# A change to a kernel

A Trainium2 kernel in raw Bass. Each change is traced through the code before it is run; then its result is given, and at the end why.

## The inputs

From the reference program:

~~~python
D_MODEL = 1024
BATCH = 1
SEQ = 256
DEPTH = 2
PLE_DIM = 256
EPS = 1e-6
CHUNK = 64
ROPE_THETA = 10000.0
RET_HEADS = 4
RET_DK = 128
RET_DV = 256
RET_QK = RET_HEADS * RET_DK
RET_V = RET_HEADS * RET_DV
GDN_HEADS = 8
GDN_DK = 128
GDN_DV = 128
GDN_QK = GDN_HEADS * GDN_DK
GDN_V = GDN_HEADS * GDN_DV
GDN_CONV_DIM = 2 * GDN_QK + GDN_V
CONV_WIDTH = 4
D_FF = 2816
N_EXPERTS = 8
TOP_K = 2
D_FF_EXPERT = 1408
N_DENSE = (DEPTH + 1) // 2
N_MOE = DEPTH // 2
OFF_RQ = RET_QK
OFF_RK = OFF_RQ + RET_QK
OFF_RV = OFF_RK + RET_V
OFF_RG = OFF_RV + RET_V
OFF_GQKV = OFF_RG + GDN_CONV_DIM
OFF_GZ = OFF_GQKV + GDN_V
OFF_GA = OFF_GZ + GDN_HEADS
OFF_GB = OFF_GA + GDN_HEADS
OFF_MG_RET = OFF_GB + D_MODEL
D_IN = OFF_MG_RET + D_MODEL
SPLIT_IDX = (OFF_RQ, OFF_RK, OFF_RV, OFF_RG, OFF_GQKV, OFF_GZ, OFF_GA, OFF_GB, OFF_MG_RET)
D_FF_2 = 4 * D_MODEL
NEG_BIG = -1e30
M_HEADS = 4
M_DIM = D_MODEL // 16
M_WIDTH = M_HEADS * M_DIM
M_CONV = 4
M_CHUNK = 128
A_HEADS = 4
Q_BLOCK = 128
def setup_inputs(seed=0):
    out = dict(first_inputs(seed))
    for name, value in second_inputs(seed + 1).items():
        if name != "x":
            out[name + "_2"] = value
    return out
def setup_inputs(seed=0):
    import zlib
    import numpy as np
    out = dict(_drawn_inputs(seed))
    spreads = {}
    factors = {'norm_ple': 8.0,
     'mlstm_norm_g_2': 8.0,
     'diff_q_norm_g_2': 5.569,
     'diff_k_norm_g_2': 5.584,
     'diff_subln_g_2': 4.465,
     'hgrn_lb_param_2': 2.857,
     'hgrn_norm_g_2': 8.0,
     'norm2_g_2': 2.724}
    for name, (base, spread) in spreads.items():
        noise = np.random.default_rng([zlib.crc32(name.encode()), seed]).standard_normal(out[name].shape)
        drawn = base * np.exp(spread * noise) if base else spread * noise
        out[name] = __import__('jax').numpy.asarray(drawn.astype(out[name].dtype))
    for name, factor in factors.items():
        out[name] = (out[name] * factor).astype(out[name].dtype)
    return out
~~~

## The kernel

This version passes the check below. Parts that the changes do not touch are left out, as marked.

~~~python
from contextlib import ExitStack, nullcontext
from itertools import accumulate
import numpy as np
from concourse import bass, mybir
ALU = mybir.AluOpType
ACT = mybir.ActivationFunctionType
AX = mybir.AxisListType
F32 = mybir.dt.float32
F32R = mybir.dt.float32r
I32 = mybir.dt.int32
U8 = mybir.dt.uint8
MUL, ADD, SUB, MAX, MIN = ALU.mult, ALU.add, ALU.subtract, ALU.max, ALU.min
P = 128
T = 256
EPS = 1e-6
CH = 1024
NRAW = 5
# ... lines 18 to 23 stand in the diff
ALL = slice(None)
DOUBLE = ("n1", 0)
ADDED = (("mix", 0), ("ffn", 0))
# ... lines 27 to 38 left out
    cols, at = {}, 0
# ... lines 40 to 54 left out
    cols, at = {}, 0
# ... lines 56 to 62 left out
def const_values():
# ... lines 64 to 66 left out
        at, k = cols[name]
# ... lines 68 to 78 left out
    lg = np.log1p(-np.exp2(-5.0 - np.arange(4)))
# ... lines 80 to 109 left out
SPEC_A = [("S", 1024), ("VN", 1024), ("qkv", 6144), ("rg", 2048), ("gz", 2048), ("mrg", 2048),
          ("GB", 2048), ("D", 1024), ("AT", 1024), ("QKD", 1024), ("X", 1024), ("XT", 1024),
          ("Y", 1024), ("rows", 512), ("cols", 72)]
SPEC_B = [("pa", 1024), ("mqk", 1024), ("mv", 1024), ("mo", 512), ("mix", 2048), ("aq", 1024), ("ak", 1024),
          ("av", 1024), ("hqk", 1024), ("hE", 1024), ("hv", 1024), ("hg", 512), ("hB", 512), ("ST", 2048),
          ("E", 4 * 384), ("STa", 2 * 384), ("rows", 1280), ("QK", 2048), ("cols", 128),
# ... lines 116 to 123 stand in the diff
def pick(pair, *ix):
    return tuple(x[ix] for x in pair)
def wide(ap, n, k):
    return ap.unsqueeze(1).broadcast_to([P, k, n])
class Signal:
    def __init__(self, steps, name):
        self.steps, self.name, self.n = steps, name, 0
        self.sem = steps.sem(name)
# ... lines 132 to 139 left out
    @property
    def last(self):
# ... lines 142 to 147 stand in the diff
        pieces = old.pieces if old else []
        sizes = [x[3] * x[5] for x in pieces]
        self.split_at = [i for i, n in enumerate(sizes) if n >= CH // 2]
        self.split_no = {i: j for j, i in enumerate(self.split_at)}
        self.offset = [0, *accumulate(n * P for n in sizes)]
        self.sems, self.at, self.slots, self.before, self.pieces, self.marks = {}, {}, {}, {}, [], {}
        self.raw = self.raw_slots(pieces, old.marks["branch"] + AHEAD) if old else []
    @staticmethod
    def raw_slots(pieces, first):
        experts = [i for i, x in enumerate(pieces) if x[0].startswith("exp_")]
# ... lines 158 to 165 left out
    def sem(self, name):
        if self.nc is None:
            return None
        if name not in self.sems:
            self.sems[name] = self.ctx.enter_context(self.nc.semaphore("s_" + name))
        return self.sems[name]
    def when(self, *key):
        if self.old is None:
            return None, 0
        name, n = self.old.at[key]
        return self.sem(name), n
# ... lines 177 to 182 left out
    def landed(self, i):
        if self.old is None:
            return None, 0
        j, turn, _ = self.raw[i]
        return self.sem(f"raw{j}"), 16 * turn
class Ring:
    def __init__(self, steps, pool, slots):
        self.steps, self.pool, self.own, self.n = steps, pool, slots, 0
# ... lines 191 to 206 left out
class Memory:
    def __init__(self, nc, ctx, drams):
        def sb(name, n, dt=F32):
            return ctx.enter_context(nc.sbuf_tensor(name, [P, n], dt))[:, :]
        self.stream, self.small, self.const, self.xT, self.pT, self.blocks, self.out = drams
# ... lines 212 to 219 stand in the diff
        self.eps, self.flag = sb("eps", 4), sb("flag", 1, I32)
        with nc.sbuf_tensor("arena", [P, ARENA], F32) as t:
            self.AR = t[:, :]
        self.ARr = sb("arena_r", ARENA, F32R)
        self.ps = ctx.enter_context(nc.psum_tensor("ps", [P, 8, 512], F32))
# ... lines 225 to 231 left out
        self.pler = self.AR[:, 13312:13824]
        self.plep = (v3(self.ARr[:, 13824:14336]), v3(self.ARr[:, 14336:14848]))
# ... lines 234 to 241 left out
        self.at = [v3(A[x], P) for x in ("AT", "VN")]
# ... lines 243 to 249 left out
        at = sum(n for _, n in SPEC_A[:7])
        self.mp = (v3(self.ARr[:, at:at + 2048]), v3(self.ARr[:, at + 2048:at + 4096]))
        AR, ARr = self.AR, self.ARr
        self.g = AR[:, 17000:17600]
        self.iota, self.iocol = self.g[:, 456:584], self.g[:, 432:433]
# ... lines 255 to 263 stand in the diff
        self.gs = [self.g[:, 440 + 2 * z:442 + 2 * z] for z in range(2)]
        at = const_layout()[0]["ret"][0]
# ... lines 266 to 268 left out
        self.over = (AR[:, 13312:14336], ARr[:, 11264:12288], ARr[:, 12288:13312])
# ... lines 270 to 272 left out
        at = (b % 2 * 64 + c * 32 + b // 2 * 8) * 256
        return self.store(l, 0)[at:at + 2048].rearrange("(h j i) -> j h i", h=8, j=16)
    def quarter(self, l, n, c, q):
        at = (c * 32 + q * 8) * 1024
# ... lines 277 to 280 left out
        at, d = 0, {}
# ... lines 282 to 288 left out
        at, n = self.scols[name, l]
        return self.SM[:, at:at + n]
    def co(self, name):
        at, n = self.ccols[name]
# ... lines 293 to 301 left out
        at = slot * T + (T if tag == DOUBLE else 0)
        return self.rsts[:, at:at + T]
    def column(self, tag):
        return {"mix": self.A["cols"][:, 62:64], "ffn": self.g[:, 400:402], "n1": self.B["cols"][:, 100:102]}[tag[0]]
    def bank(self, i):
        return self.ps[:, i, :]
# ... lines 308 to 311 left out
    def level(self, lev, turned=False):
        at = (2 * lev + turned) * P
# ... lines 314 to 327 left out
class Program:
    def __init__(self, steps, mem, engine):
        self.K, self.M, self.e = steps, mem, engine
        self.seen, self.signals, self.at, self.split = {}, {}, 0, 0
    def wait_ge(self, sem, n):
        if sem is not None and self.seen.get(sem, 0) < n:
            self.e.wait_ge(sem, n)
            self.seen[sem] = n
# ... lines 336 to 341 left out
    def mark(self, name):
        if name not in self.signals:
            self.signals[name] = Signal(self.K, name)
        return self.signals[name]
class Tensor(Program):
    def __init__(self, steps, mem, engine):
        super().__init__(steps, mem, engine)
        self.banks = {}
        self.work = self.ring(range(8))
        self.main = self.mark("tensor_main")
    def ring(self, slots, pool=None):
        return Ring(self.K, self.banks if pool is None else pool, list(slots))
# ... lines 354 to 359 left out
    def bank(self, work, *key):
        i = work.take(*key)
        self.wait_ge(*self.K.freed(*key))
        return self.M.bank(i)
# ... lines 364 to 370 left out
        at = self.split % NSPLIT * CH
# ... lines 372 to 374 left out
        self.u, self.U = ("u0", tag), self.M.operand(tag)
    def u_ready(self, k):
        return *self.u, k // 2
    def proj_T(self, work, s, tag, name, l, c0, ncol, x=None, ready=None, kt=8):
        x, ready, w = x or self.U, ready or self.u_ready, CH // kt
        for c in range(0, ncol, w):
            i, wt = self.piece(name, l, 0, kt, c0 + c, w)
            for cc in range(0, w, P):
                t = (c + cc) // P
                if t % 2 == 0:
                    b = self.bank(work, *tag, t)
                for k in range(kt):
                    self.wait_ge(*self.K.when(*ready(k)))
                    last = self.mm3(b[:, t % 2 * T:t % 2 * T + T], pick(wt, ALL, k, slice(cc, cc + P)),
                                    pick(x, ALL, k, ALL), k == 0, k == kt - 1)
                done = [("ps", *tag, t - 1)] if t % 2 else []
                if cc + P == w:
                    done.append(("used", i))
                if done:
                    last.then_inc(*s(*done))
            yield
    def values(self, tag, name, l, c0, n, g=0, end=False):
# ... lines 397 to 413 left out
        M = self.M
# ... lines 415 to 432 left out
        M, b = self.M, self.bank(self.work, "norm", tag)
# ... lines 434 to 438 left out
    def columns(self, tag):
        b, r = self.bank(self.work, "rc", tag), self.M.factor(tag, self.K.slot("rs", tag))
        self.wait_ge(*self.K.when("rs", tag))
        for t in range(2):
            last = self.mm(b[:, t:t + 1], r[0:1, t * P:(t + 1) * P], self.M.onesrow[0:1, 0:1], True, True)
        last.then_inc(*self.main("ps", "rc", tag))
# ... lines 445 to 453 left out
        for n, _ in enumerate(self.values(*end, end=True)):
# ... lines 455 to 510 left out
    def ffn(self, name, norm, groups, meanwhile=None):
        rest, kept, due = self.ring(range(4, 8)), self.work, None
        for g, (gate, up, dn, l, f0, nf) in enumerate(groups):
            self.hidden((name, g), up, gate, l, f0, nf, None if g else norm)
# ... lines 515 to 521 stand in the diff
                    acc.take("acc", name, d)
            due = ((name, g), dn, l, f0, nf, self.M.hid[g % 2], g == 0, g == len(groups) - 1)
        self.down(*due)
        self.work = kept
    def delta_gates(self, l):
        K, M = self.K, self.M
        work, s = self.ring((4,)), self.mark("tensor_decays")
# ... lines 529 to 537 left out
        self.wait_ge(*K.when("rows", l))
# ... lines 539 to 551 left out
        work, s = self.ring((2, 3)), self.mark("tensor_sums")
# ... lines 553 to 558 left out
        work, s = self.ring((7,)), self.mark("tensor_finish")
# ... lines 560 to 567 left out
        K, M = self.K, self.M
        A, work, s = M.A, self.ring(range(5)), self.mark("tensor_delta")
        qkv = v3(A["qkv"])
        r_b = A["rows"][0:8, 0:T]
        X, XT, Y, S, VN = (*(v3(A[n], P) for n in ("X", "XT", "Y", "S")), M.vn)
# ... lines 573 to 683 left out
        work, s = self.ring((6,)), self.mark("tensor_rotate")
# ... lines 685 to 690 left out
        K, M = self.K, self.M
        work, s = self.ring((6, 7)), self.mark("tensor_retention")
# ... lines 693 to 719 left out
        for at in (0, 4):
            yield from self.proj_T(self.ring((5,)), self.mark("tensor_vconv"), ("vconv", l, at), "w_in", l, 5120 + at * P, 512)
    def branches(self, l):
        work, s = self.ring((5, 6)), self.mark("tensor_branches")
# ... lines 724 to 729 left out
    def layer_a(self, l):
        K, M, s = self.K, self.M, self.main
# ... lines 732 to 741 left out
        for _ in self.proj_T(self.work, s, ("br", l), "w_br_gdn", l, 0, 1024, M.gop, lambda k: ("gop", l, 1, k // 4)):
            pass
        for _ in self.proj_T(self.work, s, ("wout", l), "w_out", l, 0, 1024, M.mp, lambda k: ("mp", l, k // 2)):
# ... lines 745 to 752 stand in the diff
            self.ffn(("ffn", l), ("ffn", l), [("ffn_w_gate", "ffn_w_up", "ffn_w_down", 0, g * 1408, 11) for g in range(2)], embed)
        self.normed(("ple", l))
        self.sums(("ple", l), range(3))
# ... lines 756 to 779 left out
    def moe(self, meanwhile):
        K, M, s, kept = self.K, self.M, self.main, self.work
        r_cum = M.rows8[2]
        self.work = self.ring(range(6))
# ... lines 784 to 786 left out
        for t in range(2):
            for k in range(8):
                self.wait_ge(*K.when(*self.u_ready(k)))
                last = self.mm3(b[:, t * 8:t * 8 + 8], pick(M.U, ALL, k, slice(t * P, (t + 1) * P)),
# ... lines 791 to 801 stand in the diff
                    for k in range(4):
                        last = self.mm(b[:, k * P:(k + 1) * P], M.U[i][:, h * 4 + k, t * P:(t + 1) * P], M.identr, True, True)
                    last.then_inc(*s("ps", "un", i, t, h))
        b = self.bank(self.work, "gsel")
        self.wait_ge(*K.when("gates"))
        for i in range(2):
            for t in range(2):
# ... lines 809 to 826 stand in the diff
    def expert_piece(self, w, *which):
        if w == "main":
            return self.piece(*which)
        n, ncol = which[3] * which[5], which[5]
        self.over_split += 1
        self.wait_ge(self.K.sem("over_lo"), self.over_split)
        return self.over_split - 1, tuple(v3(x[:, 0:n], ncol) for x in self.M.over[1:])
    def slot_rows(self, w, s, work, e):
        K, M = self.K, self.M
        sel = M.SEL[:, :, e % 2 * P:e % 2 * P + P]
        b = self.bank(work, "sb", w, e)
        self.wait_ge(*K.when("cols", w))
        self.wait_ge(*K.when("sel", w, e // 2))
        self.wait_ge(*K.when("rc", ("ffn", 1)))
# ... lines 841 to 844 left out
        last.then_inc(*s("ps", "sb", w, e))
    def gather(self, w, s, work, q, i):
        K, M = self.K, self.M
        self.wait_ge(*K.when("sel", w, q))
        for j in range(4):
            b = self.bank(work, "ug", w, q, i, j)
            for t in range(2):
                self.wait_ge(*K.when("un", i, t, j // 2))
            for d in range(2):
                at = (j * 2 + d) * P
                for t in range(2):
                    last = self.mm(b[:, d * T:(d + 1) * T], M.uN[i][:, t, at:at + P], M.SEL[:, t, :], t == 0, t == 1)
# ... lines 857 to 863 stand in the diff
                i, wt = self.expert_piece(w, name, e, k0, 2, f0, n)
                for k in range(2):
                    for part in range(2):
                        self.wait_ge(*self.K.when("ug", w, e // 2, part, (k0 + k) // 2))
# ... lines 868 to 893 left out
    def scatter(self, w, s, work, e):
        K, M = self.K, self.M
        selT = M.SELT[e % 2]
        for d in range(0, 8, 2):
# ... lines 898 to 900 left out
            for dd in range(2):
                for i in range(2):
# ... lines 903 to 909 stand in the diff
        for i, r in enumerate((M.rows8[4], M.rows8[5])):
            for t in range(2):
# ... lines 912 to 917 stand in the diff
        for e in range(8):
            self.gate_up(w, s, work, e, 0)
            if e:
                self.scatter(w, s, work, e - 1)
            self.gate_up(w, s, work, e, 1)
            self.turn(w, s, work, e, 0)
            if e < 7:
                self.slot_rows(w, s, work, e + 1)
            self.gate_up(w, s, work, e, 2)
            self.turn(w, s, work, e, 1)
            if e < 6:
                self.gather(w, s, work, e // 2 + 1, e % 2)
            self.expert_down(w, s, ybank, e, range(0, 4))
            self.turn(w, s, work, e, 2)
            self.expert_down(w, s, ybank, e, range(4, 11))
        self.scatter(w, s, work, 7)
    def gate_rows(self, l):
        K, M = self.K, self.M
        work, s = self.ring((0, 1)), self.mark("tensor_rows")
# ... lines 937 to 957 left out
        K, M = self.K, self.M
        B, work, s = M.B, self.ring((2, 0, 1)), self.mark("tensor_mlstm")
# ... lines 960 to 962 left out
        work = self.ring((0, 1))
# ... lines 964 to 977 left out
        for pt in range(2):
# ... lines 979 to 987 left out
        for pt in range(2):
# ... lines 989 to 994 left out
        for pt in range(2):
# ... lines 996 to 1000 left out
        for tag, c0 in (("mo", 768), ("hg", 3336)):
            yield from self.proj_T(self.ring((2,)), s, (tag, l), "w_in_2", l, c0, 256)
    def group_norms(self, l):
        s, M = self.mark("tensor_norms"), self.M
# ... lines 1005 to 1011 left out
        K, M = self.K, self.M
        B, work, s = M.B, self.ring((3, 4, 5)), self.mark("tensor_attention")
# ... lines 1014 to 1022 left out
        for which, t in (("aq", 0), ("aq", 2), ("ak", 0)):
# ... lines 1024 to 1078 left out
        K, M = self.K, self.M
        B, work, s = M.B, self.ring((6, 7)), self.mark("tensor_hgrn")
# ... lines 1081 to 1096 left out
        for pt in range(2):
# ... lines 1098 to 1101 left out
        K, s, x, held = self.K, self.main, self.M.mixp, []
# ... lines 1103 to 1134 left out
class Scalar(Program):
    def __init__(self, steps, mem, engine):
        super().__init__(steps, mem, engine)
        self.next, self.table = 0, None
        self.pool, self.rpool = {}, {}
        self.scr, self.rsc, self.rst = self.ring(range(4)), self.ring(range(4, 7)), self.rring((0, 2))
        self.main = self.mark("scalar_main")
    def ring(self, slots, pool=None):
        return Ring(self.K, self.pool if pool is None else pool, list(slots))
# ... lines 1144 to 1149 left out
        K, M = self.K, self.M
        plan = K.old.pieces if K.old else []
# ... lines 1152 to 1166 left out
    def act(self, o, a, f, bias=0.0, scale=1.0, acc=None):
        if f in (ACT.Sigmoid, ACT.Silu):
            self.table = f
        return self.e.activation(o, a, f, bias=bias, scale=scale, accum_out=acc)
    def bank(self, *key):
        return self.M.bank(self.K.slot(*key))
# ... lines 1173 to 1182 left out
        self.act(x, x, ACT.Exp, scale=-0.5).then_inc(*s(*r))
    def gain(self, tag, htag, q):
        s, M, U, g = self.main, self.M, self.M.operand(tag), self.M.gain(tag)
# ... lines 1186 to 1196 left out
        s, M = self.main, self.M
# ... lines 1198 to 1212 left out
    def columns(self, tag):
        self.wait_ge(*self.K.when("ps", "rc", tag))
        self.act(self.M.column(tag), self.bank("rc", tag)[:, 0:2], ACT.Copy).then_inc(
            *self.main(("rc", tag), ("free", "rc", tag)))
    def opening(self, tag, first, end):
        s, U = self.main, self.M.U
        for _ in range(4):
# ... lines 1220 to 1233 left out
    def hidden(self, tag, gate, nf, H, before, norm=None):
# ... lines 1235 to 1259 left out
    def ffn(self, name, norm, gate, groups, nf, after, meanwhile=None):
        for g in range(groups):
            self.hidden((name, g), gate, nf, self.M.hid[g % 2], ("down", (name, g - 2), nf - 1) if g > 1 else None,
                        None if g else norm)
            if g:
# ... lines 1265 to 1271 stand in the diff
            for q in range(4):
                self.gain(after, name, q)
        for _ in range(LAST - 1):
            self.ahead()
    def delta_gates(self, l):
        K, M, s = self.K, self.M, self.mark("scalar_decays")
# ... lines 1278 to 1281 left out
        self.act(cols[0:8, 60:61], M.sm("a_log", l)[0:8, :], ACT.Exp).then_inc(*s("na", l))
        self.wait_ge(*K.when("ps", "ga", l))
        self.act(r_b, self.bank("ga", l)[32:40, 0:T], ACT.Exp, scale=-1.0).then_inc(*s("eb", l))
# ... lines 1285 to 1287 left out
        self.act(r_e, r_e, ACT.Exp, scale=-1.0).then_inc(*s())
# ... lines 1289 to 1292 left out
        self.act(cols[:, 0:32], self.bank("gcol", l)[:, 0:32], ACT.Copy).then_inc(*s(("gcol", l), ("free", "gcol", l)))
# ... lines 1294 to 1347 left out
        K, M = self.K, self.M
        A, s = M.A, self.mark("scalar_delta")
        qkv = v3(A["qkv"])
        X, Y, S, VN = v3(A["X"], P), v3(A["Y"], P), v3(A["S"], P), M.vn
# ... lines 1352 to 1391 left out
        M, s, ring = self.M, self.mark("scalar_finish"), self.ring((2, 3))
# ... lines 1393 to 1415 left out
        K, M, s = self.K, self.M, self.mark("scalar_retention")
# ... lines 1417 to 1442 left out
        s, ring = self.mark("scalar_rotate"), self.ring((4, 5))
# ... lines 1444 to 1459 left out
        K, M, s, ring = self.K, self.M, self.mark("scalar_branches"), self.ring((0, 1))
# ... lines 1461 to 1467 left out
    def ret_values(self, l, g):
        rv = self.M.A["gz"].rearrange("p (t v) -> p t v", v=1024)
        for t in range(2):
            self.wait_ge(*self.K.when("ps", "rv", l, g, t))
            self.act(rv[:, t, g:g + 512], self.bank("rv", l, g, t), ACT.Copy,
                     scale=self.M.column(("mix", l))[:, t:t + 1]).then_inc(*self.main(("rv", l, g, t), ("free", "rv", l, g, t)))
    def layer_a(self, l):
        K, M, s = self.K, self.M, self.main
# ... lines 1476 to 1478 left out
        if l == 0:
            self.act(M.identr, M.ident, ACT.Copy).then_inc(*s("ident"))
            self.act(M.router[0], v3(M.sm("router"), 8), ACT.Copy).then_inc(*s("router hi"))
# ... lines 1482 to 1486 left out
        def merged(q):
            self.wait_ge(*K.when("merged", l, 2 * q))
            self.act(M.mp[0][:, 2 * q:2 * q + 2, :], v3(M.A["mrg"])[:, 2 * q:2 * q + 2, :], ACT.Copy).then_inc(
# ... lines 1490 to 1495 left out
        for t in range(8):
# ... lines 1497 to 1511 stand in the diff
            self.ffn(("ffn", l), ("ffn", l), True, 2, 11, ("ple", l), embed)
# ... lines 1513 to 1515 left out
        after = DOUBLE if l else ("mix", 1)
# ... lines 1517 to 1526 left out
        self.gain(after, ("pg", l), 3)
# ... lines 1528 to 1551 stand in the diff
        with self.e.If(v == 1):
            self.over_split, self.scr = 0, self.ring(range(4), {})
            self.experts("over", self.mark("scalar_over"))
            self.wait_ge(*K.when("scattered", "over", 7, 6))
        self.seen, self.table, self.scr = kept, table, scr
        self.experts("main", s)
    def expert_ahead(self, w, n):
        if w == "main":
            return self.ahead()
        K, j = self.K, self.over_split
        self.over_split += 1
        self.wait_ge(K.sem("over_raw"), 16 * (j + 1))
        if j:
            self.wait_ge(*K.when("over used", j - 1))
        self.e.activation(self.M.over[1][:, 0:n], self.M.over[0][:, 0:n], ACT.Copy).then_inc(K.sem("over_hi"), 1)
    def gather(self, w, s, q, i):
        K, M = self.K, self.M
        for j in range(4):
            if q > 1:
                self.wait_ge(*K.when("ps", "gu", w, 2 * q - 3, 2, 1))
            self.wait_ge(*K.when("ps", "ug", w, q, i, j))
# ... lines 1573 to 1576 left out
        for _ in range(8):
# ... lines 1578 to 1590 left out
    def expert_down(self, w, s, e, fs):
        K, M = self.K, self.M
        for _ in fs:
            self.expert_ahead(w, CH)
        if fs[-1] == 10:
            for n in range(2):
# ... lines 1597 to 1600 left out
                self.act(M.YP[0][:, n * 512:(n + 1) * 512], self.bank("y", w, e, n), ACT.Copy,
                         scale=M.gs[e % 2][:, 0:1]).then_inc(*s("yph", w, e, n))
    def experts(self, w, s):
        for i in range(2):
            self.gather(w, s, 0, i)
        for e in range(8):
            self.gate_up(w, s, e, 0)
            self.gate_up(w, s, e, 1)
            self.turn(w, s, e, 0)
            self.gate_up(w, s, e, 2)
            self.turn(w, s, e, 1)
            if e < 6:
                self.gather(w, s, e // 2 + 1, e % 2)
            self.expert_down(w, s, e, range(0, 4))
            self.turn(w, s, e, 2)
            self.expert_down(w, s, e, range(4, 11))
    def group_norms(self, l):
        M, K, s = self.M, self.K, self.mark("scalar_norms")
# ... lines 1619 to 1630 left out
        for _ in range(n):
# ... lines 1632 to 1634 left out
        K, M, s = self.K, self.M, self.mark("scalar_late")
# ... lines 1636 to 1643 left out
        K, s = self.K, self.mark("scalar_rows")
# ... lines 1645 to 1647 left out
        self.act(rE, rE, ACT.Exp, scale=-1.0).then_inc(*s())
# ... lines 1649 to 1656 left out
        K, M = self.K, self.M
# ... lines 1658 to 1677 left out
        self.act(x, x, ACT.Exp, scale=-1.0).then_inc(*s("minv", l))
# ... lines 1679 to 1704 left out
        K, M = self.K, self.M
# ... lines 1706 to 1717 left out
        for which in ("aq", "ak"):
# ... lines 1719 to 1722 left out
        K, M, cols, s = self.K, self.M, self.M.B["cols"], self.mark("scalar_attention")
# ... lines 1724 to 1738 left out
        K, M, s = self.K, self.M, self.mark("scalar_aturned")
# ... lines 1740 to 1754 left out
        K, M = self.K, self.M
# ... lines 1756 to 1767 left out
        self.act(hk, b, ACT.Sigmoid, scale=-1.0).then_inc(*s(("hk0", l), ("free", "hq", l, 2)))
# ... lines 1769 to 1791 left out
        K, M, s = self.K, self.M, self.main
# ... lines 1793 to 1811 left out
class Vector(Program):
    def __init__(self, steps, mem, engine):
        super().__init__(steps, mem, engine)
        self.next = 0
        self.main = self.mark("vector_main")
# ... lines 1817 to 1820 left out
        K, M = self.K, self.M
        plan = K.old.pieces if K.old else []
# ... lines 1823 to 1832 left out
    def tt(self, o, a, b, op):
        return self.e.tensor_tensor(o, a, b, op)
    def ts(self, o, a, x, op0, y=None, op1=None):
        if op1 is None:
            return self.e.tensor_scalar(o, a, x, None, op0)
        return self.e.tensor_scalar(o, a, x, y, op0, op1)
    def stt(self, o, a, x, b, op0, op1):
        return self.e.scalar_tensor_tensor(out=o, in0=a, scalar=x, in1=b, op0=op0, op1=op1)
    def bank(self, *key):
        return self.M.bank(self.K.slot(*key))
# ... lines 1843 to 1854 left out
    def opening(self, tag):
        K, M, s, U = self.K, self.M, self.main, self.M.U
# ... lines 1857 to 1889 left out
    def hidden(self, tag, norm, gate, nf, H, before, end=False):
# ... lines 1891 to 1897 left out
        for j in range(nf):
# ... lines 1899 to 1914 left out
            else:
# ... lines 1916 to 1918 left out
                self.wait_ge(*K.when("rs", norm))
# ... lines 1920 to 1923 left out
    def ffn(self, name, norm, gate, groups, nf, after, meanwhile=None):
        K, M, s = self.K, self.M, self.main
        for g in range(groups):
            self.hidden((name, g), norm, gate, nf, M.hid[g % 2], ("down", (name, g - 2), nf - 1) if g > 1 else None,
                        g == groups - 1)
            if g:
# ... lines 1930 to 1936 stand in the diff
        for d in range(4):
            self.wait_ge(*K.when("acc", name, d))
            self.tt(M.hT[:, 2 * d:2 * d + 2, :], acc[:, d, :, :], M.hT[:, 2 * d:2 * d + 2, :], ADD).then_inc(
# ... lines 1940 to 2182 left out
    def layer_a(self, l):
# ... lines 2184 to 2190 left out
        if l == 0:
            self.wait_ge(*K.when("router hi"))
            self.tt(M.router[1], v3(M.sm("router"), 8), M.router[0].bitcast(F32), SUB).then_inc(*s("router"))
        def low(q):
            self.wait_ge(*K.when("mh", l, q))
            self.tt(M.mp[1][:, 2 * q:2 * q + 2, :], mrg[:, 2 * q:2 * q + 2, :],
                    M.mp[0][:, 2 * q:2 * q + 2, :].bitcast(F32), SUB).then_inc(*s("mp", l, q))
# ... lines 2198 to 2210 left out
        if l:
            gf = M.sm("norm_final")
# ... lines 2213 to 2223 stand in the diff
            self.ffn(("ffn", l), ("ffn", l), True, 2, 11, ("ple", l), embed)
        r, after = self.factor(("ple", l)), DOUBLE if l else ("mix", 1)
        for t in range(8):
            self.ahead()
            if t % 2:
                b, x = v3(self.bank("pg", l, t - 1)), v3(self.scr("silu", "pg", l, t - 1))
                self.wait_ge(*K.freed("silu", "pg", l, t - 1))
                self.wait_ge(*K.when("rs", ("ple", l)))
# ... lines 2232 to 2234 left out
                self.wait_ge(*K.when("ple", l, t - 1))
# ... lines 2236 to 2243 left out
    def moe(self, meanwhile):
        K, M, s, e_ = self.K, self.M, self.main, self.e
# ... lines 2246 to 2249 left out
        mx, sm_ = g[:, 32:34], g[:, 34:36]
        def each(x):
# ... lines 2252 to 2261 stand in the diff
        self.tt(e, L, each(mx), SUB).then_inc(*s("shifted"))
        jlt = M.co("jlt").rearrange("p (i j) -> p i j", j=8)
# ... lines 2264 to 2272 left out
        e_.tensor_copy(M.iocol, self.bank("io")[:, 0:1]).then_inc(*s(("iocol",), ("free", "io")))
# ... lines 2274 to 2276 left out
        e_.tensor_reduce(g[:, 312:328], g[:, 40:168].rearrange("p (i j) -> p i j", j=8), AX.X, ADD).then_inc(*s())
        self.wait_ge(*s.last)
# ... lines 2279 to 2285 stand in the diff
        e_.reciprocal(sm_, sm_).then_inc(*s())
        self.wait_ge(*s.last)
        self.tt(gt, e, each(sm_), MUL).then_inc(*s("gates"))
        for t in range(2):
# ... lines 2290 to 2311 stand in the diff
        if w == "main":
            return self.ahead()
        K, M, j = self.K, self.M, self.over_split
        self.over_split += 1
        self.wait_ge(K.sem("over_hi"), j + 1)
        self.tt(M.over[2][:, 0:n], M.over[0][:, 0:n], M.over[1][:, 0:n].bitcast(F32), SUB).then_inc(K.sem("over_lo"), 1)
    def select(self, w, s, q):
        K, M = self.K, self.M
        self.wait_ge(*K.when("cols", w))
        if q:
            self.wait_ge(*K.when("ps", "sb", w, 2 * q - 1))
            self.wait_ge(*K.when("ps", "ug", w, q - 1, 1, 3))
# ... lines 2324 to 2327 left out
        last.then_inc(*s("sel", w, q))
    def select_T(self, w, s, e):
        K, M = self.K, self.M
        b = self.bank("sb", w, e)
        self.wait_ge(*K.when("ps", "sb", w, e))
# ... lines 2333 to 2346 left out
    def turn(self, w, s, e, c):
# ... lines 2348 to 2350 left out
        self.tt(lo, v3(self.bank("tn", w, e, c)[:, 0:n], P), hi.bitcast(F32), SUB).then_inc(
            *s(("htl", w, e, c), ("free", "tn", w, e, c)))
    def expert_down(self, w, s, e, fs):
# ... lines 2354 to 2356 left out
        if fs[-1] == 10:
            for n in range(2):
                hi, lo = (x[:, n * 512:(n + 1) * 512] for x in M.YP)
                self.wait_ge(*K.when("yph", w, e, n))
                self.stt(lo, self.bank("y", w, e, n), M.gs[e % 2][:, 0:1], hi.bitcast(F32), MUL, SUB).then_inc(
                    *s(("free", "y", w, e, n), *([("yp", w, e)] if n else [])))
    def scatter(self, w, s, e):
        M, end = self.M, w == "main" and e == 7
        for d in range(0, 8, 2):
            self.wait_ge(*self.K.when("ps", "sc", w, e, d))
            h = M.hT[:, d:d + 2, :]
            self.tt(h, v3(self.bank("sc", w, e, d)), h, ADD).then_inc(
                *s(("scattered", w, e, d), ("free", "sc", w, e, d),
                   *([("h", ("ffn", 1), d // 2)] if end else [])))
            if end and d:
# ... lines 2372 to 2378 stand in the diff
            self.ts(r_tmp, r_fit, -1.0, MUL, 1.0, ADD).then_inc(*s())
            self.ts(r_slot, r_cum, -float(CAP), ADD).then_inc(*s())
            self.wait_ge(*s.last)
            self.tt(r_tmp, r_tmp, r_sel, MUL).then_inc(*s())
            self.wait_ge(*s.last)
            self.tt(M.rows8r, r_slot, r_tmp, MUL).then_inc(*s())
        else:
            self.tt(r_tmp, r_fit, r_sel, MUL).then_inc(*s())
# ... lines 2387 to 2396 stand in the diff
            if e:
                self.scatter(w, s, e - 1)
            self.gate_up(w, s, e, 1)
            self.turn(w, s, e, 0)
            if e < 7:
                self.select_T(w, s, e + 1)
            if e % 2 == 0 and e < 6:
                self.select(w, s, e // 2 + 1)
            self.gate_up(w, s, e, 2)
            self.turn(w, s, e, 1)
            self.expert_down(w, s, e, range(0, 4))
            self.turn(w, s, e, 2)
            self.expert_down(w, s, e, range(4, 11))
        self.scatter(w, s, 7)
# ... lines 2411 to 2747 left out
class Sync(Program):
    def weights(self, to):
        K, M = self.K, self.M
        plan = K.old.pieces if K.old else []
        while self.at < min(to, len(plan)):
            i, self.at = self.at, self.at + 1
            n = plan[i][3] * plan[i][5]
            j, _, last = K.raw[i]
            if last in K.split_no:
                self.wait_ge(K.sem("weight_lo"), K.split_no[last] + 1)
            elif last >= 0:
                self.wait_ge(*K.when("used", last))
            src = M.stream[K.offset[i]:K.offset[i] + n * P].rearrange("(p n) -> p n", p=P)
            self.e.dma_start(M.raw[j][:, 0:n], src).then_inc(K.sem(f"raw{j}"), 16)
    def inverses(self, l):
# ... lines 2763 to 2775 left out
        for n, key in enumerate(("inv", "invT")):
            after(LATER[3 + n], "decayed", l, 1)
            self.wait_ge(*K.when(key, l))
            rows = M.store(l, 1 + n).rearrange("(n b w) -> b n w", b=2, w=512)
# ... lines 2780 to 2792 left out
    def overflow(self):
        K, M = self.K, self.M
        plan = K.old.pieces if K.old else []
        again = [i for i, x in enumerate(plan) if x[0].startswith("exp_")]
        for j, i in enumerate(again):
# ... lines 2798 to 2801 left out
            self.e.dma_start(M.over[0][:, 0:n], src).then_inc(K.sem("over_raw"), 16)
    def run(self):
        K, M = self.K, self.M
        plan = K.old.pieces if K.old else []
# ... lines 2806 to 2814 left out
        for i in range(3):
            self.weights(7 + 2 * i)
            a = slice(384 + (n - 384) * i // 3, 384 + (n - 384) * (i + 1) // 3)
# ... lines 2818 to 2825 stand in the diff
        self.wait_ge(*K.when("flag"))
        v = self.e.value_load(M.flag[0:1, 0:1], min_val=0, max_val=1)
        kept = dict(self.seen)
        with self.e.If(v == 1):
            self.overflow()
            self.wait_ge(*K.when("scattered", "over", 7, 6))
        self.seen = kept
        self.weights(len(plan))
        for q in range(4):
            self.wait_ge(*K.when("h", ("ffn2", 1), q))
            a = slice(q * 512, q * 512 + 512)
# ... lines 2837 to 2839 left out
def build(nc, *drams):
    with ExitStack() as ctx:
# ... lines 2842 to 2848 left out
        def _(e):
            Tensor(steps, mem, e).run()
        @block.vector
        def _(e):
            Vector(steps, mem, e).run()
        @block.scalar
        def _(e):
            Scalar(steps, mem, e).run()
        @block.gpsimd
        def _(e):
            Pool(steps, mem, e).run()
        @block.sync
        def _(e):
# ... lines 2862 to 2864 left out
def kernel(**inputs):
# ... lines 2866 to 2890 left out
    def rows(x, k):
# ... lines 2892 to 2923 left out
~~~

## The check

Each version is built for the chip and then run in the instruction-level simulator with its race detector on. The run must end, and the outputs must be finite and agree with the reference within bounds. A version can fail by a data race, a semaphore race, a deadlock, NaN or inf, wrong values, a read of memory that it has not written, or a refusal by the build. The simulator fills memory that was never written with NaN and refuses most reads of bytes that still belong to an earlier tile. The race detector takes semaphore waits and drains, with what follows from them, as order. Queue order serves between TensorE's matmuls and transposes, except in the row-tile case below; on another engine it does not order a compute instruction's write after an earlier compute instruction's read, whatever the distance. It also counts as data races, when nothing orders them, two engines on one PSUM bank and 32-partition quadrant, reads included; two matmuls from different row tiles of one tiling mode into one bank and quadrant; and two Pool instructions in which different Q7 cores both read or both write the same 16 partitions, the cores being counted from each operand's start partition. A wait on an engine's compute instruction covers its earlier compute instructions. Most reads of SBUF or PSUM bytes last written under another tensor's name are refused, padding included.

## Change 1, to the kernel above

~~~diff
--- before.py
+++ after.py
@@ -18,6 +18,7 @@
 MORE = 5
 NSPLIT = 4
 AHEAD = 3
+OFF = 16
 STEP = 8
 ARENA = 23128
 CAP = 128
@@ -116,8 +117,6 @@
           ("mixh", 2048), ("r1", 256), ("gains", 16), ("mask", 128)]
 def v3(ap, n=T):
     return ap.rearrange("p (a t) -> p a t", t=n)
-def apart(ap, n):
-    return v3(ap, n + STEP)[:, :, 0:n]
 def later(ap, lev):
     s = 1 << lev
     return ap.rearrange("p h (n s) -> p h n s", s=2 * s)[:, :, :, s:2 * s]
@@ -142,6 +141,20 @@
         return self.sem, self.n
     def ago(self, k):
         return self.sem, self.n - k
+class Tiles:
+    def __init__(self, ap, c0=0, c1=T):
+        self.ap, self.c0, self.c1 = ap, c0, c1
+    def __getitem__(self, ix):
+        p, k, c = ix
+        c0, c1 = self.c0 + (c.start or 0), self.c1 if c.stop is None else self.c0 + c.stop
+        if isinstance(k, slice):
+            assert k.stop == k.start + 2 and k.start % 2 == 0
+            n = T + (STEP if k.stop == 8 else 0)
+            return v3(self.ap[p, k.start * T:k.start * T + 2 * n], n)[:, :, c0:c1]
+        at = k * T + (STEP if k == 7 else 0)
+        return self.ap[p, at + c0:at + c1]
+    def columns(self, c0, c1):
+        return Tiles(self.ap, c0, c1)
 class Steps:
     def __init__(self, nc, ctx, old):
         self.nc, self.ctx, self.old = nc, ctx, old
@@ -212,8 +225,8 @@
         self.SM, self.CO = sb("SM", small_layout()[1]), sb("CO", const_layout()[1])
         raw = sb("raw", NRAW * CH)
         self.whi, self.wlo = sb("whi", NSPLIT * CH, F32R), sb("wlo", NSPLIT * CH, F32R)
-        self.h = sb("h", 2048)
-        self.hT, self.U = v3(self.h), tuple(apart(sb(x, 2048 + 8 * STEP, F32R), T) for x in ("uh", "ul"))
+        self.h, uh, ul = sb("h", 2048), sb("uh", 2048 + 2 * OFF, F32R), sb("ul", 2048 + 2 * OFF, F32R)
+        self.hT, self.U = v3(self.h), tuple(Tiles(x[:, OFF:2048 + 2 * OFF]) for x in (uh, ul))
         self.identr = sb("ident_r", P, F32R)
         self.router = [v3(sb(x, 64, F32R), 8) for x in ("router_hi", "router_lo")]
         self.scrs, self.rsts = sb("scr", 7 * 512), sb("rst", 2 * 512)
@@ -255,9 +268,10 @@
         self.rows8 = [AR[0:8, 20672 + i * T:20672 + (i + 1) * T] for i in range(6)]
         self.rows8r = ARr[0:8, 20672 + 4 * T:20672 + 5 * T]
         self.uN = [ARr[:, i * 2048:(i + 1) * 2048].rearrange("p (t d) -> p t d", t=2) for i in range(2)]
-        self.UG = [[v3(ARr[:, 4096 + i * 2048:6144 + i * 2048]) for i in range(2)], self.U]
-        n = 11 * (P + STEP)
-        self.HT = [apart(ARr[:, 8192 + i * n:8192 + (i + 1) * n], P) for i in range(2)]
+        at = 4096 + OFF
+        self.UG = [[Tiles(ARr[:, at + i * (2048 + 2 * OFF):at + (i + 1) * (2048 + 2 * OFF)]) for i in range(2)], self.U]
+        at += 2 * (2048 + 2 * OFF)
+        self.HT = [v3(ARr[:, at + i * 1408:at + (i + 1) * 1408], P) for i in range(2)]
         self.YP = [ARr[:, 17600 + i * 1024:18624 + i * 1024] for i in range(2)]
         self.SEL = v3(ARr[:, 19648:20160])
         self.SELT = [ARr[:, 20160 + z * T:20160 + (z + 1) * T] for z in range(2)]
@@ -515,7 +529,8 @@
             if due:
                 self.down(*due)
             elif meanwhile:
-                meanwhile()
+                for _ in meanwhile():
+                    pass
             if g == 0:
                 self.work, acc = rest, self.ring(range(4))
                 for d in range(4):
@@ -745,8 +760,7 @@
             pass
         self.normed(("ffn", l))
         def embed():
-            for _ in self.proj_T(self.work, s, ("ple", l), "w_ple", l, 0, 1024, M.plep, lambda k: ("plep", l), 2):
-                pass
+            return self.proj_T(self.work, s, ("ple", l), "w_ple", l, 0, 1024, M.plep, lambda k: ("plep", l), 2)
         if l:
             self.moe(embed)
         else:
@@ -791,11 +805,13 @@
                                 pick(M.router, ALL, k, ALL), k == 0, k == 7)
         last.then_inc(*s("ps", "lg"))
         self.sums(("ffn", 1), (3,))
+        embed = meanwhile()
         b = self.bank(self.work, "io")
         self.wait_ge(*K.when("iota"))
         self.e.transpose(b[:, 0:P], M.iota, M.ident).then_inc(*s("ps", "io"))
-        self.columns(("ffn", 1))
         for i in range(2):
+            if i:
+                self.columns(("ffn", 1))
             for t in range(2):
                 for h in range(2):
                     b = self.bank(self.work, "un", i, t, h)
@@ -809,18 +825,26 @@
                 last = self.e.transpose(b[0:8, i * T + t * P:i * T + (t + 1) * P],
                                         M.g[:, 296 + 16 * i + t * 8:304 + 16 * i + t * 8], M.ident)
         last.then_inc(*s("ps", "gsel"))
-        meanwhile()
+        next(embed)
         b = self.bank(self.work, "cum")
         self.wait_ge(*K.when("fit"))
         self.e.transpose(b[0:1, 0:8], r_cum[:, T - 1:T], M.ident[0:8, 0:8]).then_inc(*s("ps", "cum"))
+        self.places("main", s, self.work)
+        next(embed)
+        assert next(embed, "end") == "end"
         self.K.marks["branch"] = len(self.K.pieces)
         self.wait_ge(*K.when("flag"))
         v = self.e.value_load(M.flag[0:1, 0:1], min_val=0, max_val=1)
         seen = dict(self.seen)
         with self.e.If(v == 1):
-            self.over_split = 0
-            self.experts("over", self.mark("tensor_over"), self.ring(range(6), {}), self.ring((6, 7), {}))
+            self.over_split, over, work = 0, self.mark("tensor_over"), self.ring(range(6), {})
+            self.wait_ge(*K.when("ple", 1, 6))
+            self.wait_ge(*K.when("sel", "main", 0))
+            self.places("over", over, work)
+            self.experts("over", over, work, self.ring((6, 7), {}))
             self.wait_ge(*K.when("scattered", "over", 7, 6))
+            self.places("again", over, work)
+            self.wait_ge(*K.when("sel", "again", 0))
         self.seen = seen
         self.experts("main", s, self.work, self.ring((6, 7)))
         self.work = kept
@@ -857,7 +881,7 @@
             last.then_inc(*s("ps", "ug", w, q, i, j))
     def gate_up(self, w, s, work, e, c):
         f0, n = c * 512, min(512, 1408 - c * 512)
-        ug = [x[:, :, e % 2 * P:e % 2 * P + P] for x in self.M.UG[e // 2 % 2]]
+        ug = [x.columns(e % 2 * P, e % 2 * P + P) for x in self.M.UG[e // 2 % 2]]
         for g, name in enumerate(("exp_w_gate", "exp_w_up")):
             b = self.bank(work, "gu", w, e, c, g)
             for k0 in range(0, 8, 2):
@@ -903,7 +927,7 @@
                     last = self.mm(b[:, dd * T:(dd + 1) * T], M.YP[i][:, (d + dd) * P:(d + dd + 1) * P], selT,
                                    i == 0, i == 1)
             last.then_inc(*s("ps", "sc", w, e, d))
-    def experts(self, w, s, work, ybank):
+    def places(self, w, s, work):
         K, M = self.K, self.M
         b = self.bank(work, "mt", w)
         self.wait_ge(*K.when("slots", w))
@@ -912,6 +936,7 @@
                 at = (i * 2 + t) * 8
                 last = self.e.transpose(b[:, at:at + 8], r[:, t * P:(t + 1) * P], M.ident[0:8, 0:8])
         last.then_inc(*s("ps", "mt", w))
+    def experts(self, w, s, work, ybank):
         self.slot_rows(w, s, work, 0)
         for i in range(2):
             self.gather(w, s, work, 0, i)
@@ -1265,7 +1290,8 @@
                 for _ in range(nf):
                     self.ahead()
             elif meanwhile:
-                meanwhile()
+                for _ in meanwhile():
+                    pass
         for _ in range(nf - LAST + 1):
             self.ahead()
         if after:
@@ -1497,15 +1523,16 @@
             self.ahead()
             if t % 2:
                 self.gain(("ffn", l), ("wout", l), t // 2)
+        self.wait_ge(K.sem("pt"), 16 * (l + 1))
+        self.act(M.plep[0], v3(M.pler), ACT.Copy).then_inc(*s("ph", l))
         def embed():
-            self.wait_ge(K.sem("pt"), 16 * (l + 1))
-            self.act(M.plep[0], v3(M.pler), ACT.Copy).then_inc(*s("ph", l))
             for i in range(2):
                 self.ahead()
                 for t in range(4 * i, 4 * i + 4, 2):
                     self.wait_ge(*K.when("ps", "ple", l, t))
                     self.act(M.plet[:, t:t + 2, :], v3(self.bank("ple", l, t)), ACT.Copy).then_inc(
                         *s(("ple", l, t), ("free", "ple", l, t)))
+                yield
         if l:
             self.moe(embed)
         else:
@@ -1528,24 +1555,28 @@
     def moe(self, meanwhile):
         K, M, s = self.K, self.M, self.main
         e = M.g[:, 16:32]
+        def turned(*which):
+            for i, t, h in which:
+                self.wait_ge(*K.when("ps", "un", i, t, h))
+                self.act(M.uN[i][:, t, h * 512:(h + 1) * 512], self.bank("un", i, t, h), ACT.Copy).then_inc(
+                    *s(("un", i, t, h), ("free", "un", i, t, h)))
         self.factors(("ffn", 1))
+        turned((0, 0, 0), (0, 0, 1))
         self.columns(("ffn", 1))
         self.ln_exp()
         self.wait_ge(*K.when("shifted"))
-        self.act(e, e, ACT.Exp).then_inc(*s("expd"))
-        for i in range(2):
-            for t in range(2):
-                for h in range(2):
-                    if i and h:
-                        continue
-                    self.wait_ge(*K.when("ps", "un", i, t, h))
-                    self.act(M.uN[i][:, t, h * 512:(h + 1) * 512], self.bank("un", i, t, h), ACT.Copy).then_inc(
-                        *s(("un", i, t, h), ("free", "un", i, t, h)))
-        meanwhile()
+        self.wait_ge(*K.when("rc", ("ffn", 1)))
+        for t in range(2):
+            last = self.act(e[:, t * 8:t * 8 + 8], e[:, t * 8:t * 8 + 8], ACT.Exp, scale=M.column(("ffn", 1))[:, t:t + 1])
+        last.then_inc(*s("expd"))
+        turned((0, 1, 0), (0, 1, 1), (1, 0, 0))
         self.wait_ge(*K.when("ps", "gsel"))
         b = self.bank("gsel")
-        self.act(M.rows8[0], b[0:8, 0:T], ACT.Copy).then_inc(*s())
-        self.act(M.rows8[1], b[0:8, T:2 * T], ACT.Copy).then_inc(*s(("gsel",), ("free", "gsel")))
+        self.act(M.rows8[1], b[0:8, T:2 * T], ACT.Copy).then_inc(*s("sel rows"))
+        self.act(M.rows8[0], b[0:8, 0:T], ACT.Copy).then_inc(*s(("gsel",), ("free", "gsel")))
+        turned((1, 1, 0))
+        for _ in meanwhile():
+            pass
         self.wait_ge(*K.when("flag"))
         v = self.e.value_load(M.flag[0:1, 0:1], min_val=0, max_val=1)
         kept, table, scr = dict(self.seen), self.table, self.scr
@@ -1930,7 +1961,8 @@
                 for _ in range(nf):
                     self.ahead()
             elif meanwhile:
-                meanwhile()
+                for _ in meanwhile():
+                    pass
         for _ in range(nf - LAST + 1):
             self.ahead()
         acc = M.ps[:, 0:4, :].rearrange("p b (a t) -> p b a t", a=2)
@@ -2213,11 +2245,12 @@
             self.tt(M.gains[:, 0:8], gf, M.sm("norm1_g_2"), MUL)
             self.tt(M.gains[:, 8:16], gf, gf, MUL).then_inc(*s("gains"))
         self.to_h(s, ("wout", l), ("ffn", l))
+        self.wait_ge(*K.when("ph", l))
+        self.tt(M.plep[1], v3(M.pler), M.plep[0].bitcast(F32), SUB).then_inc(*s("plep", l))
         def embed():
-            self.wait_ge(*K.when("ph", l))
-            self.tt(M.plep[1], v3(M.pler), M.plep[0].bitcast(F32), SUB).then_inc(*s("plep", l))
             for _ in range(2):
                 self.ahead()
+                yield
         if l:
             self.moe(embed)
         else:
@@ -2252,10 +2285,7 @@
             return x.unsqueeze(2).broadcast_to([P, 2, 8])
         e_.tensor_tensor_scan(M.iota, M.ones, M.ones, 0.0, MUL, ADD).then_inc(*s("iota"))
         self.wait_ge(*K.when("ps", "lg"))
-        r = M.column(("ffn", 1))
-        self.wait_ge(*K.when("rc", ("ffn", 1)))
-        self.ts(g[:, 0:8], self.bank("lg")[:, 0:8], r[:, 0:1], MUL)
-        self.ts(g[:, 8:16], self.bank("lg")[:, 8:16], r[:, 1:2], MUL).then_inc(*s(("free", "lg"), ("free", "rs", ("ffn", 1))))
+        e_.tensor_copy(g[:, 0:16], self.bank("lg")[:, 0:16]).then_inc(*s("free", "lg"))
         self.wait_ge(*s.last)
         e_.tensor_reduce(mx, L, AX.X, MAX).then_inc(*s())
         self.wait_ge(*s.last)
@@ -2279,7 +2309,7 @@
         self.ts(g[:, 312:328], g[:, 312:328], 2.0, ALU.is_lt).then_inc(*s())
         self.wait_ge(*s.last)
         self.wait_ge(*K.when("expd"))
-        self.tt(g[:, 16:32], g[:, 16:32], g[:, 312:328], MUL).then_inc(*s())
+        self.tt(g[:, 16:32], g[:, 16:32], g[:, 312:328], MUL).then_inc(*s("free", "rs", ("ffn", 1)))
         self.wait_ge(*s.last)
         e_.tensor_reduce(sm_, e, AX.X, ADD).then_inc(*s())
         self.wait_ge(*s.last)
@@ -2290,22 +2320,30 @@
             self.wait_ge(*K.when("ps", "un", 1, t, 1))
             e_.tensor_copy(M.uN[1][:, t, 512:1024], self.bank("un", 1, t, 1)).then_inc(
                 *s(("un", 1, t, 1), ("free", "un", 1, t, 1)))
-        meanwhile()
-        self.wait_ge(*K.when("gsel"))
+        embed = meanwhile()
+        self.wait_ge(*K.when("sel rows"))
         e_.tensor_tensor_scan(r_cum, M.onesrow[0:8, :], r_sel, 0.0, MUL, ADD).then_inc(*s())
         self.wait_ge(*s.last)
         self.ts(r_fit, r_cum, float(CAP), ALU.is_le).then_inc(*s("fit"))
+        self.places("main", s)
+        next(embed)
         self.wait_ge(*K.when("ps", "cum"))
         e_.tensor_reduce(g[0:1, 36:37], self.bank("cum")[0:1, 0:8], AX.X, MAX).then_inc(*s("free", "cum"))
         self.wait_ge(*s.last)
         self.ts(M.flag[0:1, 0:1], g[0:1, 36:37], float(CAP), ALU.is_gt).then_inc(*s("flag"))
-        self.wait_ge(*s.last)
+        self.placed("main", s)
+        next(embed)
+        self.wait_ge(*K.when("flag"))
         v = e_.value_load(M.flag[0:1, 0:1], min_val=0, max_val=1)
         kept = dict(self.seen)
         with e_.If(v == 1):
-            self.over_split = 0
-            self.experts("over", self.mark("vector_over"))
+            self.over_split, over = 0, self.mark("vector_over")
+            self.places("over", over)
+            self.placed("over", over)
+            self.experts("over", over)
             self.wait_ge(*K.when("scattered", "over", 7, 6))
+            self.places("again", over)
+            self.placed("again", over)
         self.seen = kept
         self.experts("main", s)
     def expert_ahead(self, w, n):
@@ -2372,7 +2410,7 @@
                 self.low(("ple", 1), d // 2 - 1)
         if end:
             self.low(("ple", 1), 3)
-    def experts(self, w, s):
+    def places(self, w, s):
         K, M = self.K, self.M
         r_gate, r_sel, r_cum, r_fit, r_slot, r_tmp = M.rows8
         if w == "over":
@@ -2387,10 +2425,14 @@
             self.wait_ge(*s.last)
             self.tt(M.rows8r, r_cum, r_tmp, MUL).then_inc(*s())
         self.wait_ge(*s.last)
+        self.wait_ge(*K.when("gsel"))
         self.tt(r_tmp, r_tmp, r_gate, MUL).then_inc(*s("slots", w))
+    def placed(self, w, s):
+        K, M = self.K, self.M
         self.wait_ge(*K.when("ps", "mt", w))
         self.e.tensor_copy(M.g[:, 328:360], self.bank("mt", w)[:, 0:32]).then_inc(*s(("cols", w), ("free", "mt", w)))
         self.select(w, s, 0)
+    def experts(self, w, s):
         self.select_T(w, s, 0)
         for e in range(8):
             self.gate_up(w, s, e, 0)
@@ -2818,8 +2860,7 @@
             self.e.dma_start(M.CO[:, a], M.const[:, a]).then_inc(K.sem(CONSTS[i + 1]), 16)
         for l in range(2):
             self.inverses(l)
-            embed = next((i for i, x in enumerate(plan) if x[:2] == ("w_ple", l)), 0)
-            self.weights(embed)
+            self.weights(next((i for i, x in enumerate(plan) if x[:2] == ("w_out", l)), 0) + 8)
             self.wait_ge(*K.when("mp", l, 3))
             self.e.dma_start(M.pler, M.pT[l]).then_inc(K.sem("pt"), 16)
         self.weights(K.old.marks["branch"] + AHEAD if K.old else 0)
~~~

### Trace

1. The diff, in order.
 - `OFF = 16`; `apart` goes; class `Tiles` indexes 256-column tiles with an 8-column gap before tile 7.
 - `uh`/`ul` become 2080 columns; `UG[0]` and `HT` move in `arena_r`.
 - `embed` becomes a generator on Tensor, Scalar and Vector; plain `ffn` drains it.
 - Tensor `moe`: `columns` moves between the two `un` groups; embed is split around `cum` and `mt`; `places` leaves `experts`; the overflow branch gains waits and an "again" rebuild.
 - Scalar: the `ph` copy moves earlier; `turned` is reordered; Exp takes the norm factor as scale; `sel rows` is new.
 - Vector: the `plep` subtraction moves earlier; `lg` is copied unscaled; `free rs` moves; `places`/`placed` are split and run before the branch.
 - Sync: weights stop at `w_out` + 8 before the `pler` load.

2. Does `Tiles` stay in bounds? The view is columns 16..2080, 2064 long. k=0 gives 0..256 and k=3 gives 768..1024. k=6 gives 1536..1792 and k=7 starts at 1800 and ends at 2056. The slice 6:8 takes 1536..2064 with n=264, so its tiles start at 1536 and 1800, which matches. `columns(128, 256)` with ALL gives 128..256. Closed.

3. Arena layout: `uN` 0..4096; `UG[0]` 4112..6192 and 6192..8272; `HT` 8272..9680 and 9680..11088. `over` starts at 11264. No overlap. `uh` and `ul` shrink from 2112 columns to 2080, so space does not grow.

4. Can the early `ph` copy hit live data? `plep[0]` is 13824..14336 (`mrg`), `plep[1]` is 14336..14848 (`GB`). Scalar waits on `pt`, and Sync issues that DMA only after `("mp", l, 3)`, which Vector signals after reading `mrg`. Vector then waits `ph`. The same chain as before orders both writes.

5. Can Sync block itself? `w_out` has 8 pieces (kt=8, w=128), so `weights(index + 8)` stops after piece `w_out`+7. Its raw slot needs the piece five earlier, `w_out`+2, to be split, which does not wait for `pt`. Splits beyond `w_out`+7 need Sync to pass `mp 3`; Scalar and Vector produce that before the `wout` loop. Scalar reaches its `pt` wait only after that loop. No cycle in the printed lines; `inverses` is partly left out.

6. Are routing values kept? Before: softmax of r·L. Now `e = L - max`, then `Exp` with `scale=r`, the column of that token tile. A positive norm factor keeps the order, so the ranking agrees. Scalar waits `("rc", ("ffn", 1))` before taking its own column as scale, and `shifted` before reading `e`. The second Exp carries `expd`, which covers the first. Values hold.

7. PSUM ring of six banks in `moe`: norm 0, lg 1, io 2, un(0,..) 3,4,5,0, rc 1, un(1,..) 2,3,4,5, gsel 0, ple0 1, ple2 2, cum 3, mt 4, ple4 5, ple6 0.
 - rc needs `free lg`, which no longer depends on rc. This closes the new cycle risk.
 - Scalar takes un 000 and 001 before `columns`; Tensor issued them before rc.
 - un(1,1,1) needs un(0,1,0), evacuated after `expd`; `expd` needs rc and `shifted`, both earlier.
 - mt needs un(1,1,0), evacuated right after `gsel`.
 - ple6 needs `free gsel`. Every release has an earlier source.

8. Generators: `w_ple` with kt=2, w=512 yields after c=0 and c=512; the third `next` returns "end", so the assert holds. Scalar iteration 0 waits ple 0 and 2, which Tensor issues before `cum`. Iteration 1 waits ple 4 and 6, after `mt`. Vector does one `ahead` before waiting on `cum` and one after `placed`. `slots main` is signalled before either, so Tensor reaches ple 4. `branch + AHEAD` still covers the pieces split.

9. Rows: Vector scans `r_sel` after `sel rows`; `r_gate` is read only after `gsel`. Tensor reads `r_cum` for `cum` after `fit`, and `places("main")` does not rewrite it. The flag is loaded after `when("flag")`. `free rs` now follows `expd`, which follows rc and so Tensor's read of the row. Closed.

10. What did `flag` cover? Before, all embed matmuls preceded `cum`, so `flag` implied that `plep` was fully read. Now half two follows `mt`, and `flag` implies only half one. After `flag`, Sync runs `overflow()`, whose DMA writes `over[0]` = 13312..14336, over `plep[0]` 13824..14336. The new `wait_ge(*K.when("ple", 1, 6))` stands on Tensor, not Sync. The printed lines give Sync no such order, though four lines before the DMA are left out. With the flag at 1 this would be a data race. It is taken only if an expert has more than 128 of 256 tokens, against a mean of 64.

11. On the ordinary path Sync goes from `flag` to `weights(len(plan))`, which may use the `MORE` extra raw slots. Their addresses and first waits are left out. If one lay over 13824..14848, the same loss of order would show there; no printed line places one there.

12. Overflow branch otherwise: fresh bank pools start after ple 6 and `sel main 0`; "again" rebuilds columns and SEL before the main experts, on its own marks. Closed.

13. Forecast: banks, generators, values and Sync's early stop close on printed lines. The riskiest new access is embed's second read of `plep` after `flag`. On the ordinary path no printed write reaches it, and the visible conflicting write lies in a branch that a mean load of 64 makes unlikely. A pass is somewhat likelier than not, with a data race as the main alternative.

Verdict before the run: it passes the check (chance of passing: 58 in 100).

### Result

The version failed with a data race.

~~~text
RaceCondition: Single-core race (core 0)
READ(arena) without proper synchronization with prior op WRITE(arena) which is DVE instruction #959, but this READ is only synchronized with DVE instructions through #958.
Prior Instruction I-20632 : DVE TensorScalarPtr wait:S[s_vector_main]>=196 out=[dt.float32@arena_set+21440:[[23128, 8], [1, 256]]] in=[dt.float32@arena_set+21184:[[23128, 8], [1, 256]], 128] op0=AluOpType.is_le reverse0=False op1=AluOpType.bypass reverse1=False apply_transpose=False is_tensor_scalar_addr=False is_scalar_tensor_tensor=False is_tensor_tensor_scan=False negate_second_output=False  update:S[s_vector_main]++1
Current Instruction I-20633 : DVE TensorTensor out=[dt.float32@arena_set+21952:[[23128, 8], [1, 256]]] in=[dt.float32@arena_set+21440:[[23128, 8], [1, 256]], dt.float32@arena_set+20928:[[23128, 8], [1, 256]]] op=AluOpType.mult  update:S[s_vector_main]++1
~~~

## Trying a fix

Vector's rows start at 20672, 256 columns apart. DVE #959 (I-20632) is the `is_le` that reads `r_cum` at 21184 and writes `r_fit` at 21440; its own wait, `vector_main` 196, covers the scan. I-20633 multiplies `r_fit` by `r_sel` (20928) into `r_tmp` (21952), synchronized only through #958. The change calls `places("main", s)` straight after the instruction that signals `fit`. Formerly waits on `cum` and `flag` lay between them; queue position gives no such order. The repair needs a wait on `s.last` before that call. Inside `places` it would serve no other caller: both branch calls come after this wait. Step 10 found another order lost by the split: `flag` no longer covers embed's second read of `plep`, so Sync also has to wait for `("ple", 1, 6)` before its later loads.

~~~diff
--- before.py
+++ after.py
@@ -2326,4 +2326,5 @@
         self.wait_ge(*s.last)
         self.ts(r_fit, r_cum, float(CAP), ALU.is_le).then_inc(*s("fit"))
+        self.wait_ge(*s.last)
         self.places("main", s)
         next(embed)
@@ -2867,4 +2868,5 @@
         self.wait_ge(*K.when("flag"))
         v = self.e.value_load(M.flag[0:1, 0:1], min_val=0, max_val=1)
+        self.wait_ge(*K.when("ple", 1, 6))
         kept = dict(self.seen)
         with self.e.If(v == 1):
~~~

The first wait orders the `r_fit` write before its read; later steps of `places` already wait on `s.last`. The second orders the last embed matmuls, through Scalar's copy, before Sync's later writes. It should not deadlock, since Sync has already issued loads through `branch + AHEAD`, past the `w_ple` pieces. The remaining risk is a race hidden behind this first one, in earlier writes of `SEL` or the columns or in left-out lines. A pass is likelier than not. Chance of passing: 70 in 100.

The patched version passed the check.

The run confirms that the reported race is gone and that no other fails the check; the version was not run on a chip. The `s.last` wait cures the missing order and gives up no part of the change.

No run tested the Sync wait alone. It stands before the `If`, so it also holds the ordinary path's remaining weights until Scalar's copy, giving up that overlap. No printed ordinary-path write needs it, but the addresses of the `MORE` raw slots are left out. The output also does not show whether the flag was 1, so the pass is no evidence about the order before `overflow()`.

## Why change 1 failed

The stated check decides: it takes semaphore waits and drains, with what follows from them, as order, and between compute instructions lets queue order serve only for TensorE's matmuls and transposes, except in the row-tile case. A Vector read of what an earlier Vector instruction wrote therefore needs a wait that covers the writer, on it or on a later instruction of its engine, or a drain, directly or through what follows from other waits.

Before the change, `places` headed `experts`, behind the `self.wait_ge(*s.last)` after `flag`. That wait on a later Vector instruction covered `fit` too.

For the chip, the Trainium skill's VectorE page says the DRAIN does not make a same-engine read-after-write safe. Its stale readings were for a `[P,1]` scalar and a tile's tail. A full 256-element row read from its head is not among them, so stale values in this exact shape are unsettled, though the ordering is not guaranteed.

The trace in hindsight. Step 9 failed. It says "Tensor reads `r_cum` for `cum` after `fit`, and `places("main")` does not rewrite it", then closes. It checked Tensor's use of the rows and `r_gate`, but never Vector's own read of `r_fit`.

Step 13 was therefore wrong to call embed's second read of `plep` the riskiest new access. Its statement that values close rests on step 6, whose arithmetic this failure does not touch.

Step 10's suspicion, `overflow()` against `plep`, was sound on the printed lines. In the patched version Sync waits on `("ple", 1, 6)` before both `self.overflow()` and the remaining weights. No run shows whether the failing version would have raced there.

To carry over. When a block of Vector instructions is moved earlier, list the waits it used to follow, and check that each of its reads and writes is still ordered, by a wait, a drain or what follows from them, after the earlier accesses that it conflicts with. A wait on a later compute instruction of the same engine covers an earlier compute instruction.
